# A change to a kernel

A Trainium2 kernel in Tile. Each change is traced through the code before it is run; then its result is given, and at the end why.

## The inputs

From the reference program:

~~~python
D_MODEL = 1024
BATCH = 1
SEQ = 512
DEPTH = 1
CTX_LEN = 256
GRID_W = 64
W_BRANCH = D_MODEL
N_BRANCH = 3
LRU_BLOCKS = 8
LRU_BW = W_BRANCH // LRU_BLOCKS
LRU_C = 8.0
CONV_W = 4
DIFF_HEAD_DIM = 64
DIFF_V_DIM = 2 * DIFF_HEAD_DIM
DIFF_HEADS = W_BRANCH // DIFF_V_DIM
SGU_GROUPS = 8
CHUNK = 128
Q_BLOCK = 128
ROPE_BASE = 10000.0
LN_EPS = 1e-5
RMS_EPS = 1e-5
D_IN = 9 * W_BRANCH + N_BRANCH * D_MODEL
SPLIT_POINTS = tuple(W_BRANCH * i for i in range(1, 10))
f32 = jnp.float32
kernel_name = "hybrid_rglru_diffattn_sgu_diffusion_block"
_first_inputs = setup_inputs
_narrow_inputs = setup_inputs
~~~

The reference program's inputs, by name, type and shape:

~~~text
x: float32 [1, 512, 1024]
c: float32 [1, 1024]
ctx: float32 [1, 256, 1024]
c_ctx: float32 [1024]
w_ada: float32 [1, 1024, 3072]
b_ada: float32 [1, 3072]
w_in: float32 [1, 1024, 12288]
b_in: float32 [1, 12288]
conv_w: float32 [1, 4, 1024]
conv_b: float32 [1, 1024]
lru_wa: float32 [1, 2, 8, 128, 128]
lru_ba: float32 [1, 2, 1024]
lru_wx: float32 [1, 2, 8, 128, 128]
lru_bx: float32 [1, 2, 1024]
lru_lambda: float32 [1, 2, 1024]
diff_lambda: float32 [1, 4, 64]
diff_norm_g: float32 [1, 128]
sgu_ln_g: float32 [1, 1024]
sgu_ln_b: float32 [1, 1024]
sgu_w: float32 [1, 8, 128, 128]
sgu_b: float32 [1, 8, 128]
w_branch: float32 [1, 3, 1024, 1024]
w_out: float32 [1, 1024, 1024]
ln_g: float32 [1, 1024]
ln_b: float32 [1, 1024]
~~~

## The kernel

This version passes the check below. Parts that the changes do not touch are left out, as marked.

~~~python
from contextlib import ExitStack
import numpy as np
import concourse.bass as bass
import concourse.tile as tile
from concourse import mybir
from concourse.masks import make_identity
from concourse._compat import with_exitstack
F32 = mybir.dt.float32
F32R = mybir.dt.float32r
AF = mybir.ActivationFunctionType
ALU = mybir.AluOpType
PSUM = bass.MemoryType.PSUM
P = 128
D = 1024
KT = 8
T = 512
TC = 256
TA = T + TC
H = 8
CW = 256
ALPHA = 2.0 ** 0.25
EPS = 1e-5
@with_exitstack
def block_kernel(ctx, tc, x, c, cctx_in, c_ctx, w_ada, b_ada, w_in, b_in, conv_w, conv_b,
# ... lines 25 to 28 left out
    V, S, G, PE = nc.vector, nc.scalar, nc.gpsimd, nc.tensor
    def f(ap):
        return ap.bitcast(F32)
    ctx.enter_context(tc.manual_schedule())
    cp = ctx.enter_context(tc.tile_pool(name="cp", bufs=1))
    gp = ctx.enter_context(tc.tile_pool(name="gp", bufs=1))
    wp = ctx.enter_context(tc.tile_pool(name="wp", bufs=2))
    acc = ctx.enter_context(tc.tile_pool(name="acc", bufs=2, space=PSUM))
    big = ctx.enter_context(tc.tile_pool(name="big", bufs=3, space=PSUM))
    def acc_t(name):
        return acc.tile([P, 512], F32, tag="acc", name=name)
    def big_t(name):
        return big.tile([P, 1024], F32, tag="big", name=name)
    def split(dst_h, dst_l, src):
        S.copy(dst_h, src)
        V.tensor_tensor(dst_l, src, f(dst_h), ALU.subtract)
    def mm3(ps, A, B, asl, bsl, first=True, last=True):
        n = len(asl)
        for i in range(n):
            ah, al = A[0][asl[i]], A[1][asl[i]]
            bh, bl = B[0][bsl[i]], B[1][bsl[i]]
            PE.matmul(ps, ah, bh, start=(first and i == 0), stop=False)
            PE.matmul(ps, ah, bl, start=False, stop=False)
            PE.matmul(ps, al, bh, start=False, stop=(last and i == n - 1))
    def proj_cm(ps, W, X, n0, n1, ks=range(KT)):
        mm3(ps, W, X, [np.s_[:, k, :] for k in ks], [np.s_[:, k, n0:n1] for k in ks],
            0 in ks, KT - 1 in ks)
    def proj_tm(ps, X, tt, W, ks=range(KT)):
        mm3(ps, X, W, [np.s_[:, k, tt * P:(tt + 1) * P] for k in ks],
            [np.s_[:, k, :] for k in ks], 0 in ks, KT - 1 in ks)
    reqs, pieces, raws, parts = [], [], {}, {}
    state = {"dma": 0, "conv": 0, "use": 0, "alloc": 0, "lo": G}
    def want(kind, src, c0):
        i = len(reqs)
        reqs.append((kind, src, c0, 1 if kind == "cm" else 2))
        pieces.extend([(i, 0)] if kind == "cm" else [(i, 0), (i, 1)])
    def w_dma():
        if state["dma"] >= len(pieces):
            return
        i, part = pieces[state["dma"]]
        kind, src, c0, _ = reqs[i]
        if kind == "cm":
            raw = wp.tile([P, KT, P], F32, tag="raw", bufs=3, name=f"raw{i}")
            nc.sync.dma_start(raw, src[:, c0:c0 + P].rearrange("(k p) c -> p k c", p=P))
        else:
            raw = wp.tile([P, KT // 2, CW], F32, tag="raw", bufs=3, name=f"raw{i}_{part}")
            nc.sync.dma_start(raw, src[part * 512:part * 512 + 512, c0:c0 + CW]
                              .rearrange("(k p) c -> p k c", p=P))
        raws[state["dma"]] = raw
        state["dma"] += 1
    def w_conv():
        j = state["conv"]
        i, part = pieces[j]
        kind = reqs[i][0]
        if kind == "cm":
            t = wp.tile([P, 2, KT, P], F32R, tag="w", bufs=4, name=f"w{i}")
            parts[i] = (t[:, 0], t[:, 1])
            h, l = parts[i]
        else:
            if part == 0:
                parts[i] = tuple(wp.tile([P, KT, CW], F32R, tag="w", bufs=4, name=f"w{i}{n}")
                                 for n in "hl")
            h, l = (t[:, 4 * part:4 * part + 4] for t in parts[i])
        if part == 0:
            state["alloc"] += reqs[i][3]
        S.copy(h, raws[j])
        state["lo"].tensor_tensor(l, raws[j], f(h), ALU.subtract)
        state["conv"] += 1
        w_dma()
    def pump(n=1):
        for _ in range(n):
            if state["conv"] >= len(pieces):
                return
            i, part = pieces[state["conv"]]
            held = sum(r[3] for r in reqs[:max(state["use"] - 1, 0)])
            if part == 0 and state["alloc"] + reqs[i][3] - held > 4:
                return
            w_conv()
    def w_next():
        i = state["use"]
        state["use"] += 1
        while state["conv"] < len(pieces) and pieces[state["conv"]][0] <= i:
            w_conv()
        return parts[i]
    win = w_in[0]
    def want_qk(h):
        want("cm", win, 3 * D + h * P)
        want("cm", win, 2 * D + h * P)
    def want_v(p):
        want("tm", win, 4 * D + p * CW)
    def want_gb(p):
        want("cm", win, 5 * D + 2 * p * P)
        want("cm", win, 5 * D + (2 * p + 1) * P)
    plan = [[("v0", 0), ("v1", 0), ("gb", 0)], [("qk", 2), ("v0", 1)], [("v1", 1), ("qk", 3)],
            [("qk", 4), ("gb", 1)], [("qk", 5), ("v0", 2)], [("v1", 2), ("qk", 6)],
            [("qk", 7), ("v0", 3)], [("v1", 3), ("gb", 2)]]
    want_qk(0)
    want_qk(1)
    for blk in plan + [[("gb", 3)]]:
        for kind, i in blk:
            {"qk": want_qk, "v0": want_v, "v1": lambda i: None, "gb": want_gb}[kind](i)
    want("cm", win, 0)
    for g in range(8):
        if g < 7:
            want("cm", win, (g + 1) * P)
        want("cm", win, 10 * D + g * P)
        want("cm", w_branch[0, 1], g * P)
    for g in range(8):
        want("cm", win, D + g * P)
    for j in range(4):
        want("tm", win, 7 * D + j * CW)
    for g in range(8):
        want("cm", win, 9 * D + g * P)
        want("cm", w_branch[0, 0], g * P)
    for j in range(4):
        want("tm", win, 6 * D + j * CW)
    for g in range(8):
        want("cm", win, 8 * D + g * P)
    for g in range(8):
        want("cm", win, 11 * D + g * P)
    for g in range(8):
        want("cm", w_branch[0, 2], g * P)
    for j in range(4):
        want("tm", w_out[0], j * CW)
    ident = cp.tile([P, P], F32, name="ident")
    make_identity(nc, ident)
    ones = cp.tile([P, P], F32, name="ones")
    V.memset(ones, 1.0 / P)
    epst = cp.tile([P, 1], F32, name="epst")
    V.memset(epst, EPS)
    tiny = cp.tile([P, 1], F32, name="tiny")
    V.memset(tiny, 2.0 ** -100)
    sc16 = cp.tile([P, 16], F32, name="sc16")
    colA = cp.tile([P, P], F32, name="colA")
    colB = cp.tile([P, P], F32, name="colB")
    colC = cp.tile([P, P], F32, name="colC")
    mods = cp.tile([P, 4, KT], F32, name="mods")
    gcol = cp.tile([P, 1], F32, name="gcol")
    nlam = cp.tile([P, 1], F32, name="nlam")
    n8sp = cp.tile([P, 16], F32, name="n8sp")
    p8sp = cp.tile([P, 16], F32, name="p8sp")
    xh = gp.tile([P, 2, KT, T], F32R, tag="x", name="xhl")
    X = (xh[:, 0], xh[:, 1])
    chl = gp.tile([P, 2, KT, TC], F32R, tag="c", name="chl")
    C = (chl[:, 0], chl[:, 1])
    def bcol(t):
        return colC[:, t:t + 1]
    pre = {}
    with tc.tile_pool(name="hd", bufs=1) as hd:
        rowA = hd.tile([P, P], F32, name="rowA")
        V.memset(rowA, 0.0)
        nc.sync.dma_start(rowA[0:8, :], c[0].rearrange("(k p) -> k p", p=P))
        nc.sync.dma_start(rowA[8:16, :], c_ctx.rearrange("(k p) -> k p", p=P))
        nc.sync.dma_start(rowA[16:40, :], b_ada[0].rearrange("(k p) -> k p", p=P))
        w32 = hd.tile([P, KT, 32], F32, name="w32")
        V.memset(w32, 0.0)
        rowB = hd.tile([P, P], F32, name="rowB")
        rowC = hd.tile([P, P], F32, name="rowC")
        V.memset(rowB, 0.0)
        V.memset(rowC, 0.0)
        xtok = hd.tile([P, 4, D], F32, name="xtok")
        ctok = hd.tile([P, 2, D], F32, name="ctok")
        dl = hd.tile([P, 4, 64], F32, name="dl")
        adaw = {}
        def load_ada(r):
            for c0 in (256 * r, 1024 + 256 * r):
                t = hd.tile([P, KT, 256], F32, tag="ada", bufs=5, name=f"ada{c0}")
                nc.sync.dma_start(t, w_ada[0][:, c0:c0 + 256].rearrange("(k p) c -> p k c", p=P))
                adaw[c0] = t
        for tt in range(4):
            nc.sync.dma_start(xtok[:, tt], x[0, tt * P:(tt + 1) * P, :])
        load_ada(0)
        w_dma()
        w_dma()
        w_dma()
        for tt in range(2):
            nc.sync.dma_start(ctok[:, tt], cctx_in[0, tt * P:(tt + 1) * P, :])
        load_ada(1)
        tb = big_t("tcolA")
        PE.transpose(tb[:, 0:P], rowA, ident)
        V.tensor_copy(colA, tb[:, 0:P])
        sg = hd.tile([P, 16], F32, name="sg16")
        S.activation(sg, colA[:, 0:16], AF.Sigmoid)
        V.tensor_tensor(sc16, sg, colA[:, 0:16], ALU.mult)
        V.tensor_copy(w32[:, :, 0], sc16[:, 0:8])
        V.tensor_copy(w32[:, :, 1], sc16[:, 8:16])
        xT = gp.tile([P, KT, T], F32, tag="h", name="xT")
        cT = hd.tile([P, KT, TC], F32, name="cT")
        def to_cm(tt):
            tb = big_t(f"tx{tt}")
            src = xtok[:, tt] if tt < 4 else ctok[:, tt - 4]
            for k in range(KT):
                PE.transpose(tb[:, k * P:(k + 1) * P], src[:, k * P:(k + 1) * P], ident)
            tbv = tb.rearrange("p (k t) -> p k t", k=KT)
            if tt < 4:
                dst = xT[:, :, tt * P:(tt + 1) * P]
            else:
                dst = cT[:, :, (tt - 4) * P:(tt - 3) * P]
            V.tensor_copy(dst[:, 0:4], tbv[:, 0:4])
            S.copy(dst[:, 4:8], tbv[:, 4:8])
        adas = {}
        def ada_mm(r):
            ps = acc_t(f"ada{r}")
            for k in range(KT):
                for j in range(4):
                    c0 = 256 * r + (1024 if j >= 2 else 0)
                    PE.matmul(ps[32 * j:32 * j + 32, 0:P], w32[:, k, :],
                              adaw[c0][:, k, (j % 2) * P:(j % 2) * P + P],
                              start=(k == 0), stop=(k == KT - 1), tile_position=(0, 32 * j))
            sb = hd.tile([P, P], F32, tag="adas", bufs=2, name=f"adas{r}")
            V.tensor_copy(sb, ps[:, 0:P])
            adas[r] = sb
        def ada_cols(r):
            tp = acc_t(f"adat{r}")
            PE.transpose(tp[:, 0:P], adas[r], ident)
            tv = tp[:, 0:P].rearrange("p (t j i) -> p t j i", t=2, j=2)
            for i in range(2):
                for sc in range(2):
                    o = 16 + 8 * sc + 2 * r
                    V.scalar_tensor_tensor(mods[:, 2 * i + sc, 2 * r:2 * r + 2], tv[:, sc, :, i],
                                           float(sc), colA[:, o:o + 2], op0=ALU.add, op1=ALU.add)
        def modulate(r, i):
            src, dst, n = ((xT, xh, T), (cT, chl, TC))[i]
            ks = (2 * r, 2 * r + 1)
            xms = []
            for k in ks:
                xm = hd.tile([P, n], F32, tag=f"xm{i}", bufs=2, name=f"xm{i}_{k}")
                V.tensor_scalar(xm, src[:, k, :], mods[:, 2 * i + 1, k:k + 1],
                                mods[:, 2 * i, k:k + 1], op0=ALU.mult, op1=ALU.add)
                xms.append(xm)
            for k, xm in zip(ks, xms):
                S.copy(dst[:, 0, k, :], xm)
            for k, xm in zip(ks, xms):
                (V if i == 0 else G).tensor_tensor(dst[:, 1, k, :], xm, f(dst[:, 0, k, :]),
                                                   ALU.subtract)
        for tt in range(4):
            to_cm(tt)
        ada_mm(0)
        w_conv()
        w_conv()
        w_conv()
        ada_cols(0)
        modulate(0, 0)
        to_cm(4)
        to_cm(5)
        modulate(0, 1)
        w_conv()
        state["use"] = 4
        bks = [big_t(f"pre{i}") for i in range(3)]
        for h in range(2):
            pre["k", h], pre["q", h] = bks[h][:, 0:512], bks[h][:, 512:1024]
            pre["kc", h] = bks[2][:, 512 * h:512 * h + TC]
        for r in range(4):
            ks = range(2 * r, 2 * r + 2)
            proj_cm(pre["k", 0], parts[0], X, 0, T, ks)
            if r < 3:
                ada_mm(r + 1)
            proj_cm(pre["q", 0], parts[1], X, 0, T, ks)
            if r < 3:
                ada_cols(r + 1)
                modulate(r + 1, 0)
                modulate(r + 1, 1)
                if r < 2:
                    load_ada(r + 2)
            proj_cm(pre["k", 1], parts[2], X, 0, T, ks)
            proj_cm(pre["q", 1], parts[3], X, 0, T, ks)
            for h in range(2):
                proj_cm(pre["kc", h], parts[2 * h], C, 0, TC, ks)
        bi = b_in[0].rearrange("(k p) -> k p", p=P)
        nc.sync.dma_start(rowC[0:96, :], bi)
        nc.sync.dma_start(rowB[104:105, :], diff_norm_g)
        nc.sync.dma_start(dl, diff_lambda[0].rearrange("r d -> (r d)").partition_broadcast(P))
        nc.sync.dma_start(rowB[72:88, :], lru_lambda[0].rearrange("d (k p) -> (d k) p", p=P))
        nc.sync.dma_start(rowB[0:32, :], conv_w[0].rearrange("j (k p) -> (j k) p", p=P))
        nc.sync.dma_start(rowB[32:40, :], conv_b[0].rearrange("(k p) -> k p", p=P))
        nc.sync.dma_start(rowB[40:56, :], lru_ba[0].rearrange("d (k p) -> (d k) p", p=P))
        nc.sync.dma_start(rowB[56:72, :], lru_bx[0].rearrange("d (k p) -> (d k) p", p=P))
        nc.sync.dma_start(rowB[88:96, :], sgu_b[0])
        tb = acc_t("tcolB")
        PE.transpose(tb[:, 0:P], rowC, ident)
        PE.transpose(tb[:, P:2 * P], rowB, ident)
        V.tensor_copy(colC, tb[:, 0:P])
        V.tensor_copy(colB, tb[:, P:2 * P])
        pr = hd.tile([P, 2, 64], F32, name="pr")
        V.tensor_tensor(pr, dl[:, 0:4:2, :], dl[:, 1:4:2, :], ALU.mult)
        l2 = hd.tile([P, 2], F32, name="l2")
        V.tensor_reduce(l2, pr, mybir.AxisListType.X, ALU.add)
        e2 = hd.tile([P, 2], F32, name="e2")
        S.preload_act_table_set("natural_log_exp_and_others")
        S.activation(e2, l2, AF.Exp)
        V.scalar_tensor_tensor(nlam, e2[:, 1:2], -(0.8 - 0.6), e2[:, 0:1], op0=ALU.add,
                               op1=ALU.subtract)
        V.tensor_scalar(gcol, colB[:, 104:105], 1.0 - (0.8 - 0.6), None, op0=ALU.mult)
    sp16 = {n: cp.tile([P, 16], F32, name="sp" + n) for n in ("ab", "mx", "y", "z", "z2", "q")}
    def softplus():
        lam = colB[:, 72:88]
        ab, mx, y, z, z2, q = (sp16[n] for n in ("ab", "mx", "y", "z", "z2", "q"))
        V.tensor_scalar(ab, lam, -1.0, None, op0=ALU.mult)
        V.tensor_scalar(mx, ab, 0.0, None, op0=ALU.max)
        V.tensor_tensor(ab, ab, lam, ALU.max)
        S.activation(y, ab, AF.Exp, scale=-1.0)
        V.tensor_scalar(z, y, 2.0, None, op0=ALU.add)
        V.reciprocal(z, z)
        V.tensor_tensor(z, z, y, ALU.mult)
        V.tensor_tensor(z2, z, z, ALU.mult)
        V.memset(q, 2.0 / 19)
        for n in range(17, 0, -2):
            V.tensor_tensor(q, q, z2, ALU.mult)
            V.tensor_scalar(q, q, 2.0 / n, None, op0=ALU.add)
        V.tensor_tensor(q, q, z, ALU.mult)
        V.tensor_tensor(q, q, mx, ALU.add)
        V.tensor_scalar(p8sp, q, 8.0, None, op0=ALU.mult)
        V.tensor_scalar(n8sp, q, -8.0, None, op0=ALU.mult)
    ob = gp.tile([P, H, T], F32, tag="h", name="ob")
    shmask = [(i + 16) % 32 for i in range(32)]
    at = tc.alloc_tile_pool(name="at", bufs=1, reuse_waits="tile")
    ropc = at.tile([P, T], F32, name="ropc")
    rops = at.tile([P, T], F32, name="rops")
    nc.sync.dma_start(ropc, rope_c)
    nc.sync.dma_start(rops, rope_s)
    vhl, qds, kds, sbs = {}, {}, {}, {}
    chores = []
    def chore(cost, tag, fn):
        chores.append((cost, tag, fn))
    def drain(budget):
        while chores and budget > 0:
            cost, _, fn = chores.pop(0)
            budget -= cost
            fn()
    def drain_tag(tag):
        while any(t == tag for _, t, _ in chores):
            chores.pop(0)[2]()
    zq = []
    def z_evac(ps, b, name):
        if name in ("k1", "q1"):
            z = ob[:, 6 + (name == "q1"), :]
            S.activation(z, ps, AF.Identity, bias=b)
            return z
        if len(zq) >= 2:
            drain_tag(zq.pop(0))
        z = at.tile([P, T], F32, tag="z", bufs=2, name="z" + name)
        S.activation(z, ps, AF.Identity, bias=b)
        zq.append(name)
        return z
    def rope(z, name):
        t = {}
        def c0():
            t[0] = at.tile([P, T], F32, tag="t1", bufs=1, name="t1" + name)
            V.stream_shuffle(t[0], z, shmask)
        chore(0.6, name, c0)
        chore(0.6, name, lambda: V.tensor_tensor(z, z, ropc, ALU.mult))
        chore(0.6, name, lambda: V.tensor_tensor(t[0], t[0], rops, ALU.mult))
        chore(0.6, name, lambda: V.tensor_tensor(z, z, t[0], ALU.add))
    def q_evac(h, ps):
        n = f"q{h}"
        z = z_evac(ps, bcol(16 + h), n)
        rope(z, n)
        qd = at.tile([P, 4, T], F32R, tag="qd", bufs=2, name="qd" + n)
        qds[h] = qd
        def fin(m):
            a, b = slice(64 * m, 64 * m + 64), slice(64 - 64 * m, 128 - 64 * m)
            V.tensor_scalar(qd[a, 2 * m, :], z[a], 0.125, None, op0=ALU.mult)
            V.scalar_tensor_tensor(qd[a, 2 * m + 1, :], z[a], 0.125, f(qd[a, 2 * m, :]),
                                   op0=ALU.mult, op1=ALU.subtract)
            G.dma_start(qd[b, 2 * m:2 * m + 2, :], qd[a, 2 * m:2 * m + 2, :])
        chore(0.9, n, lambda: fin(0))
        chore(0.9, n, lambda: fin(1))
    def k_split(kd, z, sl, m):
        a, b = slice(64 * m, 64 * m + 64), slice(64 - 64 * m, 128 - 64 * m)
        V.tensor_copy(kd[a, m, sl], z[a])
        V.tensor_tensor(kd[b, m, sl], z[a], f(kd[a, m, sl]), ALU.subtract)
    def k_evac(h, ps):
        n = f"k{h}"
        z = z_evac(ps, bcol(24 + h), n)
        rope(z, n)
        kds[h] = at.tile([P, 2, TA], F32R, tag="kd", bufs=2, name="kd" + n)
        for m in range(2):
            chore(0.9, n, lambda m=m: k_split(kds[h], z, slice(0, T), m))
    def kc_evac(h, ps):
        drain_tag(f"c{h - 1}")
        zc = at.tile([P, TC], F32, tag="zc", bufs=1, name=f"zc{h}")
        S.activation(zc, ps, AF.Identity, bias=bcol(24 + h))
        for m in range(2):
            chore(0.5, f"c{h}", lambda m=m: k_split(kds[h], zc, slice(T, TA), m))
    def v_alloc(p):
        bv = at.tile([P, CW], F32, tag="bv", bufs=1, name=f"bv{p}")
        nc.sync.dma_start(bv, b_in[0, 4 * D + p * CW:4 * D + (p + 1) * CW].partition_broadcast(P))
        for h in (2 * p, 2 * p + 1):
            vhl[h] = (at.tile([P, 6, P], F32R, tag="vh", bufs=3, name=f"vh{h}"),
                      at.tile([P, 6, P], F32R, tag="vl", bufs=3, name=f"vl{h}"))
        vhl["b", p] = bv
    def v_evac(p, tt, ps):
        vt = at.tile([P, CW], F32, tag="vt", bufs=1, name=f"vt{p}_{tt}")
        V.tensor_tensor(vt, ps, vhl["b", p], ALU.add)
        for hh in range(2):
            vh, vl = vhl[2 * p + hh]
            S.copy(vh[:, tt, :], vt[:, hh * P:(hh + 1) * P])
            G.tensor_tensor(vl[:, tt, :], vt[:, hh * P:(hh + 1) * P], f(vh[:, tt, :]),
                            ALU.subtract)
    def v_group(p, W, tt):
        ps = acc_t(f"v{p}_{tt}")
        if tt < 4:
            proj_tm(ps[:, 0:CW], X, tt, W)
        else:
            proj_tm(ps[:, 0:CW], C, tt - 4, W)
        pump()
        v_evac(p, tt, ps[:, 0:CW])
    def ob_gate(h):
        G.tensor_tensor(ob[:, h, :], ob[:, h, :], sbs[h], ALU.mult)
    done = set()
    def units(kind, i):
        W = {}
        if kind == "qk":
            def u0():
                W[0] = w_next()
                ps = acc_t(f"k{i}")
                proj_cm(ps, W[0], X, 0, T)
                pump()
                k_evac(i, ps)
            def u1():
                ps = acc_t(f"kc{i}")
                proj_cm(ps[:, 0:TC], W[0], C, 0, TC)
                pump()
                kc_evac(i, ps[:, 0:TC])
            def u2():
                ps = acc_t(f"q{i}")
                proj_cm(ps, w_next(), X, 0, T)
                pump()
                q_evac(i, ps)
            return [(5.2, u0), (2.6, u1), (5.2, u2)]
        if kind in ("v0", "v1"):
            def mk(tt):
                def u():
                    if tt == 0:
                        vhl["w", i] = w_next()
                        v_alloc(i)
                    v_group(i, vhl["w", i], tt)
                return u
            return [(2.6, mk(tt)) for tt in (range(3) if kind == "v0" else range(3, 6))]
        pss = []
        def g0(hh):
            ps = acc_t(f"gb{i}{hh}")
            proj_cm(ps, w_next(), X, 0, T)
            pump()
            pss.append(ps)
            if hh == 0:
                return
            for j in range(2):
                h = 2 * i + j
                sg = at.tile([P, T], F32, tag="sg", bufs=3, name=f"sgb{h}")
                S.activation(sg, pss[j], AF.Sigmoid, bias=bcol(40 + h))
                V.scalar_tensor_tensor(sg, pss[j], bcol(40 + h), sg, op0=ALU.add, op1=ALU.mult)
                sbs[h] = sg
                if h in done:
                    ob_gate(h)
            S.preload_act_table_set("natural_log_exp_and_others")
        return [(5.2, lambda: g0(0)), (5.2, lambda: g0(1))]
    for h in range(2):
        k_evac(h, pre["k", h])
        q_evac(h, pre["q", h])
        kc_evac(h, pre["kc", h])
        if h == 0:
            drain(99)
    es, sms, wts = {}, {}, {}
    def scores(i):
        h, qt = divmod(i, 4)
        for t in (f"q{h}", f"k{h}", f"c{h}"):
            drain_tag(t)
        qs = slice(qt * P, (qt + 1) * P)
        sps = []
        for m in range(2):
            sp = big_t(f"s{i}_{m}")
            for sl in (slice(0, 512), slice(512, TA)):
                for j in range(2):
                    PE.matmul(sp[:, sl], qds[h][:, 2 * m + j, qs], kds[h][:, m, sl],
                              start=(j == 0), stop=(j == 1))
            sps.append(sp)
        return sps
    def softmax(i, sps):
        sm = at.tile([P, 2], F32, tag="sm", bufs=2, name=f"sm{i}")
        mxn = at.tile([P, 2], F32, tag="mxn", bufs=2, name=f"mxn{i}")
        es[i] = []
        for m in range(2):
            V.tensor_reduce(mxn[:, m:m + 1], sps[m][:, 0:TA], mybir.AxisListType.X, ALU.max,
                            negate=True)
            e = sps[1][:, 0:TA]
            if m == 0:
                e = at.tile([P, TA], F32, tag="e0", bufs=2, name=f"e0_{i}")
            S.activation(e, sps[m][:, 0:TA], AF.Exp, bias=mxn[:, m:m + 1], accum_out=sm[:, m:m + 1])
            es[i].append(e)
        sms[i] = sm
    def combine(i):
        sm, (e0, e1) = sms[i], es[i]
        V.reciprocal(sm, sm)
        V.tensor_tensor(sm[:, 1:2], sm[:, 1:2], nlam, ALU.mult)
        V.tensor_scalar(e0, e0, sm[:, 0:1], None, op0=ALU.mult)
        V.scalar_tensor_tensor(e0, e1, sm[:, 1:2], e0, op0=ALU.mult, op1=ALU.add)
    def transp(i):
        tp = big_t(f"t{i}")
        for kt in range(6):
            PE.transpose(tp[:, kt * P:(kt + 1) * P], es[i][0][:, kt * P:(kt + 1) * P], ident)
        return tp
    def wt_split(i, tp):
        h, qt = divmod(i, 4)
        if qt == 0:
            wts[h] = (at.tile([P, 6, T], F32R, tag="wth", name=f"wth{h}"),
                      at.tile([P, 6, T], F32R, tag="wtl", name=f"wtl{h}"))
        qs = slice(qt * P, (qt + 1) * P)
        split(wts[h][0][:, :, qs], wts[h][1][:, :, qs],
              tp[:, 0:TA].rearrange("p (k q) -> p k q", k=6))
    def values(h):
        ps = acc_t(f"o{h}")
        ix = [np.s_[:, kt, :] for kt in range(6)]
        mm3(ps, vhl[h], wts[h], ix, ix)
        sq = at.tile([P, T], F32, tag="sg", bufs=3, name=f"sq{h}")
        S.activation(sq, ps, AF.Square)
        V.tensor_scalar(ob[:, h, :], ps, gcol, None, op0=ALU.mult)
        return sq
    def rms(h, sq):
        pm = acc_t(f"ms{h}")
        PE.matmul(pm, ones, sq, start=True, stop=True)
        S.activation(sq, pm, AF.Ln, bias=epst)
        S.activation(sq, sq, AF.Exp, scale=-0.5)
        G.tensor_tensor(ob[:, h, :], ob[:, h, :], sq, ALU.mult)
        done.add(h)
        if h in sbs:
            ob_gate(h)
    def after_scores(i, sqs):
        h, qt = divmod(i, 4)
        if qt == 0 and h > 0:
            sqs.append((h - 1, values(h - 1)))
        wt_split(i, transp(i))
    def finish(sqs):
        while sqs:
            rms(*sqs.pop(0))
    sqs = []
    for i in range(4 * H):
        h, qt = divmod(i, 4)
        if qt == 0:
            todo = [u for kind, j in plan[h] for u in units(kind, j)]
            total, spent = sum(t for t, _ in todo), 0.0
        softmax(i, scores(i))
        drain(2.0)
        n = 0
        while n == 0 or (todo and (spent < total * (qt + 1) / 4 - 0.1 or qt == 3)):
            if todo:
                t, u = todo.pop(0)
                spent += t
                u()
            if n == 0:
                if i > 0:
                    after_scores(i - 1, sqs)
                combine(i)
                drain(2.5)
            else:
                finish(sqs)
                drain(1.0)
            n += 1
        finish(sqs)
        if i == 0:
            softplus()
        pump()
    todo = units("gb", 3)
    todo.pop(0)[1]()
    after_scores(31, sqs)
    todo.pop(0)[1]()
    sqs.append((7, values(7)))
    ps0 = acc_t("xa0")
    W = w_next()
    proj_cm(ps0, W, X, 0, T)
    pump()
    finish(sqs)
    ps1 = acc_t("xac0")
    proj_cm(ps1[:, 0:TC], W, C, 0, TC)
    at.release()
    g2 = ctx.enter_context(tc.tile_pool(name="g2", bufs=1, reuse_waits="tile"))
    hs = g2.tile([P, 2, KT, T], F32R, tag="hs", name="hsB")
    ha = g2.tile([P, H, T], F32, tag="h2", name="ha")
    HS = (hs[:, 0], hs[:, 1])
    lr = tc.alloc_tile_pool(name="lr", bufs=1, reuse_waits="tile")
    NJ = T + 2 + TC
    lraw, lws, xcs, xhl2, RIA = {}, {}, {}, {}, {}
    def lru_dma(g):
        wl = lr.tile([P, 4, P], F32, tag="lw", bufs=1, name=f"lw{g}")
        for j, w in enumerate((lru_wa, lru_wx)):
            nc.sync.dma_start(wl[:, j:4:2, :], w[0, :, g].rearrange("d p q -> p d q"))
        lraw[g] = wl
    def lru_w(g):
        lwh = lr.tile([P, 4, P], F32R, tag="lwh", bufs=1, name=f"lwh{g}")
        lwl = lr.tile([P, 4, P], F32R, tag="lwl", bufs=1, name=f"lwl{g}")
        S.copy(lwh, lraw[g])
        G.tensor_tensor(lwl, lraw[g], f(lwh), ALU.subtract)
        lws[g] = (lwh, lwl)
        if g < 7:
            lru_dma(g + 1)
    pad = lr.tile([P, 773], F32, name="pad")
    for a, b in ((0, 2), (514, 516), (772, 773)):
        V.memset(pad[:, a:b], 0.0)
    def conv_in(g, ps0, ps1):
        V.tensor_scalar(pad[:, 2:514], ps0, bcol(g), None, op0=ALU.add)
        V.tensor_scalar(pad[:, 516:772], ps1[:, 0:TC], bcol(g), None, op0=ALU.add)
    def conv(g):
        xc = lr.tile([P, NJ], F32, tag="xc", bufs=2, name=f"xc{g}")
        V.tensor_scalar(xc, pad[:, 0:NJ], colB[:, g:g + 1], colB[:, 32 + g:33 + g],
                        op0=ALU.mult, op1=ALU.add)
        for jj in range(1, 4):
            V.scalar_tensor_tensor(xc, pad[:, jj:jj + NJ], colB[:, 8 * jj + g:8 * jj + g + 1], xc,
                                   op0=ALU.mult, op1=ALU.add)
        xcs[g] = xc
    def conv_split(g):
        xch = lr.tile([P, NJ], F32R, tag="xch", bufs=1, name=f"xch{g}")
        xcl = lr.tile([P, NJ], F32R, tag="xcl", bufs=1, name=f"xcl{g}")
        S.copy(xch, xcs[g])
        G.tensor_tensor(xcl, xcs[g], f(xch), ALU.subtract)
        xhl2[g] = (xch, xcl)
    def blockdiag(g):
        RI = []
        for d in range(2):
            for w, bc in ((0, 40), (1, 56)):
# ... lines 648 to 650 left out
                t = lr.tile([P, NJ], F32, tag=f"ri{w}", bufs=2, name=f"rt{g}{d}{w}")
# ... lines 652 to 654 left out
        R, I = [RI[0], RI[2]], [RI[1], RI[3]]
        A = []
        for d in range(2):
            G.tensor_tensor(I[d], I[d], xcs[g], ALU.mult)
        for d in range(2):
            a = lr.tile([P, NJ], F32, tag="a", bufs=2, name=f"a{g}{d}")
# ... lines 661 to 663 left out
        for d in range(2):
            a2 = lr.tile([P, NJ], F32, tag="a2", bufs=1, name=f"a2{g}{d}")
# ... lines 666 to 668 left out
    def lru_sqrt(g):
        for r in RIA[g][0]:
            S.activation(r, r, AF.Sqrt, bias=tiny)
    def lru_scan(g):
        R, I, A = RIA[g]
# ... lines 674 to 693 left out
    for g in range(8):
        if g < 7:
            W = w_next()
# ... lines 697 to 707 left out
        if g == 0:
            for h in range(8):
                split(hs[:, 0, h, :], hs[:, 1, h, :], ob[:, h, :])
            macc = gp.tile([P, KT, T], F32, tag="h", name="macc")
        ps = acc_t(f"gt1{g}")
        proj_cm(ps, w_next(), X, 0, T)
        pump()
        sgm = lr.tile([P, T], F32, tag="sgm", bufs=1, name=f"sgm1{g}")
        S.activation(sgm, ps, AF.Sigmoid, bias=bcol(80 + g))
# ... lines 717 to 720 left out
        ps = acc_t(f"y1{g}")
# ... lines 722 to 731 left out
    sp = tc.alloc_tile_pool(name="sp", bufs=1, reuse_waits="tile")
    def silu_gate(col0, hsrc, hset, name, ps=None, before=None):
        for g in range(8):
# ... lines 735 to 740 left out
            sg = sp.tile([P, T], F32, tag="sg", bufs=2, name=f"sg{name}{g}")
# ... lines 742 to 747 left out
    hsA = g2.tile([P, 2, KT, T], F32R, tag="hs", name="hsA")
    silu_gate(1, lambda g: ha[:, g, :], hsA, "ga", ps=ps0)
    def bcast(src, name):
        t = sp.tile([P, D], F32, tag="bc", bufs=2, name=name)
        nc.sync.dma_start(t, src.partition_broadcast(P))
        return t
    def proj_tokens(dst, bias, name):
        for j in range(4):
            W = w_next()
            for tt in range(4):
                ps = acc_t(f"{name}{j}_{tt}")
                proj_tm(ps[:, 0:CW], X, tt, W)
                pump()
                V.tensor_tensor(dst[:, tt, j * CW:(j + 1) * CW], ps[:, 0:CW],
                                bias[:, j * CW:(j + 1) * CW], ALU.add)
    vz = sp.tile([P, 4, D], F32, name="vz")
    proj_tokens(vz, bcast(b_in[0, 7 * D:8 * D], "bvv"), "sv")
    lg = bcast(sgu_ln_g[0], "lg")
    lb = bcast(sgu_ln_b[0], "lb")
    mv = sp.tile([P, 4, 2], F32, name="mv")
    rs = sp.tile([P, 4], F32, name="rs")
    def ln_stats():
        for tt in range(4):
            st = sp.tile([P, 2, 6], F32, tag="st", bufs=2, name=f"st{tt}")
            for i in range(2):
                V.bn_stats(st[:, i, :], vz[:, tt, i * 512:(i + 1) * 512])
            V.bn_aggr(mv[:, tt, :], st)
        S.activation(rs, mv[:, :, 1], AF.Sqrt, bias=epst)
        V.reciprocal(rs, rs)
    def ln_apply(tt):
        V.tensor_scalar(vz[:, tt, :], vz[:, tt, :], mv[:, tt, 0:1], rs[:, tt:tt + 1],
                        op0=ALU.subtract, op1=ALU.mult)
        V.tensor_tensor(vz[:, tt, :], vz[:, tt, :], lg, ALU.mult)
        V.tensor_tensor(vz[:, tt, :], vz[:, tt, :], lb, ALU.add)
    wss = []
    def sgu_w_prep(g):
        ws = sp.tile([P, P], F32, tag="ws", bufs=3, name=f"ws{g}")
        nc.sync.dma_start(ws, sgu_w[0, g])
        tp = big_t(f"wst{g}")
        PE.transpose(tp[:, 0:P], ws, ident)
        wsh = sp.tile([P, P], F32R, tag=f"wsh{g}", name=f"wsh{g}")
        wsl = sp.tile([P, P], F32R, tag=f"wsl{g}", name=f"wsl{g}")
        split(wsh, wsl, tp[:, 0:P])
        wss.append((wsh, wsl))
    ln_stats()
    for g in range(8):
        ps = acc_t(f"gt0{g}")
        proj_cm(ps, w_next(), X, 0, T)
        pump()
        sgm = sp.tile([P, T], F32, tag="sg", bufs=2, name=f"sgm0{g}")
        S.activation(sgm, ps, AF.Sigmoid, bias=bcol(72 + g))
        ps = acc_t(f"y0{g}")
        proj_cm(ps, w_next(), (hsA[:, 0], hsA[:, 1]), 0, T)
        pump()
        V.tensor_tensor(sgm, ps, sgm, ALU.mult)
# ... lines 803 to 806 left out
    u = gp.tile([P, 4, D], F32, tag="c", name="u")
    proj_tokens(u, bcast(b_in[0, 6 * D:7 * D], "bu"), "u")
    def sgu_mm(g):
        vnh = sp.tile([P, 4, P], F32R, tag="vnh", bufs=1, name=f"vnh{g}")
        vnl = sp.tile([P, 4, P], F32R, tag="vnl", bufs=1, name=f"vnl{g}")
        gs = slice(g * P, (g + 1) * P)
        split(vnh, vnl, vz[:, :, gs])
        ps = big_t(f"sgu{g}")[:, 0:T].rearrange("p (n c) -> p n c", n=4)
        mm3(ps, wss[g], (vnh, vnl), [np.s_[:, :]], [np.s_[:, :, :]])
        V.scalar_tensor_tensor(u[:, :, gs], ps, colB[:, 88 + g:89 + g], u[:, :, gs], op0=ALU.add,
                               op1=ALU.mult)
    sut = {}
    def su_before(g):
        if g < 7:
            sgu_mm(g + 1)
        tp = big_t(f"su{g}")
        for tt in range(4):
            PE.transpose(tp[:, tt * P:(tt + 1) * P], u[:, tt, g * P:(g + 1) * P], ident)
        sut[g] = tp[:, 0:T]
    sgu_mm(0)
    hsC = g2.tile([P, 2, KT, T], F32R, tag="hs", name="hsC")
    silu_gate(8, lambda g: sut[g], hsC, "gc", before=su_before)
    sgc = g2.tile([P, KT, T], F32, tag="h2", name="sgc")
    for g in range(8):
        ps = acc_t(f"gt2{g}")
# ... lines 832 to 835 left out
    op = ctx.enter_context(tc.tile_pool(name="op", bufs=1, reuse_waits="tile"))
    lg = op.tile([P, D], F32, name="lgo")
    nc.sync.dma_start(lg, ln_g[0].partition_broadcast(P))
    lb = op.tile([P, D], F32, name="lbo")
    nc.sync.dma_start(lb, ln_b[0].partition_broadcast(P))
    gt = op.tile([P, D], F32, name="gt")
    nc.sync.dma_start(gt, b_ada[0, 2 * D:3 * D].partition_broadcast(P))
    adg = {}
    w32 = op.tile([P, KT, 32], F32, name="w32o")
    V.memset(w32, 0.0)
    V.tensor_copy(w32[:, :, 0], sc16[:, 0:8])
    def gate_load(r):
        for j in range(4):
            c0 = 2 * D + j * 256 + r * P
            t = op.tile([P, KT, P], F32, tag=f"adg{j}", name=f"adg{r}{j}")
            nc.sync.dma_start(t, w_ada[0][:, c0:c0 + P].rearrange("(k p) c -> p k c", p=P))
            adg[j] = t
    def gate_row(r):
        ps = big_t(f"gr{r}")
        for k in range(KT):
            for j in range(4):
                PE.matmul(ps[32 * j:32 * j + 32, 0:P], w32[:, k, :], adg[j][:, k, :],
                          start=(k == 0), stop=(k == KT - 1), tile_position=(0, 32 * j))
        sb = op.tile([P, P], F32, tag="grs", bufs=2, name=f"grs{r}")
        V.tensor_copy(sb, ps[:, 0:P])
        gb = op.tile([P, 4, P], F32, tag="grb", bufs=1, name=f"grb{r}")
        for j in range(4):
            G.partition_broadcast(gb[:, j, :], sb[32 * j:32 * j + 1, :])
        gv = gt.rearrange("p (j r c) -> p j r c", j=4, r=2)[:, :, r, :]
        V.tensor_tensor(gv, gv, gb, ALU.add)
    gate_load(0)
    xr = gp.tile([P, 4, D], F32, tag="c", name="xr")
    mhl = gp.tile([P, 2, KT, T], F32R, tag="x", name="mhl")
    for g in range(8):
        ps = acc_t(f"y2{g}")
        proj_cm(ps, w_next(), (hsC[:, 0], hsC[:, 1]), 0, T)
        pump()
        V.tensor_tensor(sgc[:, g, :], ps, sgc[:, g, :], ALU.mult)
        V.tensor_tensor(macc[:, g, :], macc[:, g, :], sgc[:, g, :], ALU.add)
        split(mhl[:, 0, g, :], mhl[:, 1, g, :], macc[:, g, :])
        if g == 1:
            nc.sync.dma_start(xr, x[0].rearrange("(t p) d -> p t d", p=P))
        if g == 2:
            gate_row(0)
            gate_load(1)
        if g == 5:
            gate_row(1)
    M = (mhl[:, 0], mhl[:, 1])
    def outp(tt, j, W):
        ps = acc_t(f"out{tt}_{j}")
        proj_tm(ps[:, 0:CW], M, tt, W)
        pump()
        cs = slice(j * CW, (j + 1) * CW)
        tm = op.tile([P, CW], F32, tag="tm", bufs=2, name=f"tm{tt}_{j}")
        V.tensor_tensor(tm, ps[:, 0:CW], gt[:, cs], ALU.mult)
        V.scalar_tensor_tensor(xr[:, tt, cs], xr[:, tt, cs], ALPHA, tm, op0=ALU.mult, op1=ALU.add)
    for j in range(2):
        W = w_next()
        for tt in range(4):
            outp(tt, j, W)
    W2 = w_next()
    W3 = w_next()
    for tt in range(4):
        outp(tt, 2, W2)
        outp(tt, 3, W3)
        st = op.tile([P, 2, 6], F32, tag="sto", bufs=2, name=f"sto{tt}")
        for i in range(2):
            V.bn_stats(st[:, i, :], xr[:, tt, i * 512:(i + 1) * 512])
        mv = op.tile([P, 2], F32, tag="mvo", bufs=2, name=f"mvo{tt}")
        V.bn_aggr(mv, st)
        rs = op.tile([P, 1], F32, tag="rso", bufs=2, name=f"rso{tt}")
        S.activation(rs, mv[:, 1:2], AF.Sqrt, bias=epst)
        V.reciprocal(rs, rs)
        V.tensor_scalar(xr[:, tt, :], xr[:, tt, :], mv[:, 0:1], rs, op0=ALU.subtract,
                        op1=ALU.mult)
        V.tensor_tensor(xr[:, tt, :], xr[:, tt, :], lg, ALU.mult)
        V.tensor_tensor(xr[:, tt, :], xr[:, tt, :], lb, ALU.add)
        nc.sync.dma_start(out[0, tt * P:(tt + 1) * P, :], xr[:, tt, :])
_INS = ["x", "c", "ctx", "c_ctx", "w_ada", "b_ada", "w_in", "b_in", "conv_w", "conv_b",
        "lru_wa", "lru_ba", "lru_wx", "lru_bx", "lru_lambda", "diff_lambda", "diff_norm_g",
        "sgu_ln_g", "sgu_ln_b", "sgu_w", "sgu_b", "w_branch", "w_out", "ln_g", "ln_b"]
_OUTS = [((1, T, D), "float32")]
def _rope_tables():
# ... lines 919 to 925 left out
    for p in range(P):
        a, half, k = (p // 32) % 2, (p // 16) % 2, p % 16
        ang = (row if a == 0 else col) * freqs[k]
        cs[p] = np.cos(ang)
        sn[p] = np.sin(ang) if half else -np.sin(ang)
    return cs, sn
def kernel(**inputs):
    import concourse.bacc as _bacc
# ... lines 934 to 940 left out
    for name, a in given.items():
        arrays[f"in_{name}_dram"] = a
        args.append(nc.dram_tensor(f"in_{name}_dram", a.shape, _mybir.dt.from_np(a.dtype),
                                   kind="ExternalInput").ap())
    for i, (shape, dtype) in enumerate(_OUTS):
        dt = _mybir.dt.from_np(np.dtype(dtype))
        args.append(nc.dram_tensor(f"out_{i}_dram", shape, dt, kind="ExternalOutput").ap())
# ... lines 948 to 952 left out
~~~

## The check

Each version is built for the chip and then run in the instruction-level simulator with its race detector on. The run must end, and the outputs must be finite and agree with the reference within bounds. A version can fail by a data race, a semaphore race, a deadlock, NaN or inf, wrong values, a read of memory that it has not written, or a refusal by the build. The simulator fills memory that was never written with NaN and refuses most reads of bytes that still belong to an earlier tile. Tile gives a tile its slot at its first write; tiles of one tag take their slots in the order in which the code first writes them, while other ready work may be reordered; a deadlock over slots is found when the kernel is built.

## Change 1, to the kernel above

~~~diff
--- before.py
+++ after.py
@@ -119,11 +119,12 @@
     def want_gb(p):
         want("cm", win, 5 * D + 2 * p * P)
         want("cm", win, 5 * D + (2 * p + 1) * P)
-    plan = [[("v0", 0), ("v1", 0), ("gb", 0)], [("qk", 2), ("v0", 1)], [("v1", 1), ("qk", 3)],
-            [("qk", 4), ("gb", 1)], [("qk", 5), ("v0", 2)], [("v1", 2), ("qk", 6)],
-            [("qk", 7), ("v0", 3)], [("v1", 3), ("gb", 2)]]
+    plan = [[("gb", 0)], [("qk", 2), ("v0", 1)], [("qk", 3), ("v1", 1)], [("qk", 4), ("v0", 2)],
+            [("qk", 5), ("v1", 2)], [("qk", 6), ("gb", 1)], [("qk", 7), ("v0", 3)],
+            [("v1", 3), ("gb", 2)]]
     want_qk(0)
     want_qk(1)
+    want_v(0)
     for blk in plan + [[("gb", 3)]]:
         for kind, i in blk:
             {"qk": want_qk, "v0": want_v, "v1": lambda i: None, "gb": want_gb}[kind](i)
@@ -175,6 +176,8 @@
         return colC[:, t:t + 1]
     pre = {}
     with tc.tile_pool(name="hd", bufs=1) as hd:
+        xtok = hd.tile([P, 4, D], F32, name="xtok")
+        ctok = hd.tile([P, 2, D], F32, name="ctok")
         rowA = hd.tile([P, P], F32, name="rowA")
         V.memset(rowA, 0.0)
         nc.sync.dma_start(rowA[0:8, :], c[0].rearrange("(k p) -> k p", p=P))
@@ -186,13 +189,11 @@
         rowC = hd.tile([P, P], F32, name="rowC")
         V.memset(rowB, 0.0)
         V.memset(rowC, 0.0)
-        xtok = hd.tile([P, 4, D], F32, name="xtok")
-        ctok = hd.tile([P, 2, D], F32, name="ctok")
         dl = hd.tile([P, 4, 64], F32, name="dl")
         adaw = {}
         def load_ada(r):
             for c0 in (256 * r, 1024 + 256 * r):
-                t = hd.tile([P, KT, 256], F32, tag="ada", bufs=5, name=f"ada{c0}")
+                t = hd.tile([P, KT, 256], F32, tag="ada", bufs=6, name=f"ada{c0}")
                 nc.sync.dma_start(t, w_ada[0][:, c0:c0 + 256].rearrange("(k p) c -> p k c", p=P))
                 adaw[c0] = t
         for tt in range(4):
@@ -200,10 +201,21 @@
         load_ada(0)
         w_dma()
         w_dma()
-        w_dma()
         for tt in range(2):
             nc.sync.dma_start(ctok[:, tt], cctx_in[0, tt * P:(tt + 1) * P, :])
         load_ada(1)
+        w_dma()
+        load_ada(2)
+        bi = b_in[0].rearrange("(k p) -> k p", p=P)
+        nc.sync.dma_start(rowC[0:96, :], bi)
+        nc.sync.dma_start(rowB[104:105, :], diff_norm_g)
+        nc.sync.dma_start(dl, diff_lambda[0].rearrange("r d -> (r d)").partition_broadcast(P))
+        nc.sync.dma_start(rowB[72:88, :], lru_lambda[0].rearrange("d (k p) -> (d k) p", p=P))
+        nc.sync.dma_start(rowB[0:32, :], conv_w[0].rearrange("j (k p) -> (j k) p", p=P))
+        nc.sync.dma_start(rowB[32:40, :], conv_b[0].rearrange("(k p) -> k p", p=P))
+        nc.sync.dma_start(rowB[40:56, :], lru_ba[0].rearrange("d (k p) -> (d k) p", p=P))
+        nc.sync.dma_start(rowB[56:72, :], lru_bx[0].rearrange("d (k p) -> (d k) p", p=P))
+        nc.sync.dma_start(rowB[88:96, :], sgu_b[0])
         tb = big_t("tcolA")
         PE.transpose(tb[:, 0:P], rowA, ident)
         V.tensor_copy(colA, tb[:, 0:P])
@@ -264,15 +276,15 @@
         for tt in range(4):
             to_cm(tt)
         ada_mm(0)
+        ada_cols(0)
+        state["lo"] = V
         w_conv()
         w_conv()
-        w_conv()
-        ada_cols(0)
+        load_ada(3)
         modulate(0, 0)
         to_cm(4)
         to_cm(5)
         modulate(0, 1)
-        w_conv()
         state["use"] = 4
         bks = [big_t(f"pre{i}") for i in range(3)]
         for h in range(2):
@@ -281,29 +293,23 @@
         for r in range(4):
             ks = range(2 * r, 2 * r + 2)
             proj_cm(pre["k", 0], parts[0], X, 0, T, ks)
-            if r < 3:
+            proj_cm(pre["q", 0], parts[1], X, 0, T, ks)
+            if r == 3:
+                proj_cm(pre["kc", 0], parts[0], C, 0, TC, ks)
+            else:
                 ada_mm(r + 1)
-            proj_cm(pre["q", 0], parts[1], X, 0, T, ks)
+            if r == 0:
+                w_conv()
+                w_conv()
+            proj_cm(pre["k", 1], parts[2], X, 0, T, ks)
             if r < 3:
                 ada_cols(r + 1)
                 modulate(r + 1, 0)
                 modulate(r + 1, 1)
-                if r < 2:
-                    load_ada(r + 2)
-            proj_cm(pre["k", 1], parts[2], X, 0, T, ks)
             proj_cm(pre["q", 1], parts[3], X, 0, T, ks)
-            for h in range(2):
-                proj_cm(pre["kc", h], parts[2 * h], C, 0, TC, ks)
-        bi = b_in[0].rearrange("(k p) -> k p", p=P)
-        nc.sync.dma_start(rowC[0:96, :], bi)
-        nc.sync.dma_start(rowB[104:105, :], diff_norm_g)
-        nc.sync.dma_start(dl, diff_lambda[0].rearrange("r d -> (r d)").partition_broadcast(P))
-        nc.sync.dma_start(rowB[72:88, :], lru_lambda[0].rearrange("d (k p) -> (d k) p", p=P))
-        nc.sync.dma_start(rowB[0:32, :], conv_w[0].rearrange("j (k p) -> (j k) p", p=P))
-        nc.sync.dma_start(rowB[32:40, :], conv_b[0].rearrange("(k p) -> k p", p=P))
-        nc.sync.dma_start(rowB[40:56, :], lru_ba[0].rearrange("d (k p) -> (d k) p", p=P))
-        nc.sync.dma_start(rowB[56:72, :], lru_bx[0].rearrange("d (k p) -> (d k) p", p=P))
-        nc.sync.dma_start(rowB[88:96, :], sgu_b[0])
+            if r < 3:
+                proj_cm(pre["kc", 0], parts[0], C, 0, TC, ks)
+            proj_cm(pre["kc", 1], parts[2], C, 0, TC, ks)
         tb = acc_t("tcolB")
         PE.transpose(tb[:, 0:P], rowC, ident)
         PE.transpose(tb[:, P:2 * P], rowB, ident)
@@ -488,7 +494,13 @@
         q_evac(h, pre["q", h])
         kc_evac(h, pre["kc", h])
         if h == 0:
+            w_conv()
+            w_conv()
             drain(99)
+    state["lo"] = G
+    for kind in ("v0", "v1"):
+        for _, u in units(kind, 0):
+            u()
     es, sms, wts = {}, {}, {}
     def scores(i):
         h, qt = divmod(i, 4)
@@ -576,9 +588,9 @@
                 spent += t
                 u()
             if n == 0:
+                combine(i)
                 if i > 0:
                     after_scores(i - 1, sqs)
-                combine(i)
                 drain(2.5)
             else:
                 finish(sqs)
@@ -780,9 +792,10 @@
         V.tensor_tensor(vz[:, tt, :], vz[:, tt, :], lg, ALU.mult)
         V.tensor_tensor(vz[:, tt, :], vz[:, tt, :], lb, ALU.add)
     wss = []
+    wsall = sp.tile([P, 8, P], F32, name="wsall")
+    nc.sync.dma_start(wsall, sgu_w[0].rearrange("g p q -> p g q"))
     def sgu_w_prep(g):
-        ws = sp.tile([P, P], F32, tag="ws", bufs=3, name=f"ws{g}")
-        nc.sync.dma_start(ws, sgu_w[0, g])
+        ws = wsall[:, g, :]
         tp = big_t(f"wst{g}")
         PE.transpose(tp[:, 0:P], ws, ident)
         wsh = sp.tile([P, P], F32R, tag=f"wsh{g}", name=f"wsh{g}")
@@ -881,6 +894,7 @@
         if g == 5:
             gate_row(1)
     M = (mhl[:, 0], mhl[:, 1])
+    sto = op.tile([P, 4, 3, 6], F32, name="sto")
     def outp(tt, j, W):
         ps = acc_t(f"out{tt}_{j}")
         proj_tm(ps[:, 0:CW], M, tt, W)
@@ -893,23 +907,28 @@
         W = w_next()
         for tt in range(4):
             outp(tt, j, W)
+            if j == 1:
+                V.bn_stats(sto[:, tt, 0, :], xr[:, tt, 0:512])
     W2 = w_next()
     W3 = w_next()
+    cut = 768
     for tt in range(4):
         outp(tt, 2, W2)
         outp(tt, 3, W3)
-        st = op.tile([P, 2, 6], F32, tag="sto", bufs=2, name=f"sto{tt}")
-        for i in range(2):
-            V.bn_stats(st[:, i, :], xr[:, tt, i * 512:(i + 1) * 512])
+        V.bn_stats(sto[:, tt, 1, :], xr[:, tt, 512:1024])
         mv = op.tile([P, 2], F32, tag="mvo", bufs=2, name=f"mvo{tt}")
-        V.bn_aggr(mv, st)
+        V.bn_aggr(mv, sto[:, tt, 0:2, :])
         rs = op.tile([P, 1], F32, tag="rso", bufs=2, name=f"rso{tt}")
         S.activation(rs, mv[:, 1:2], AF.Sqrt, bias=epst)
         V.reciprocal(rs, rs)
-        V.tensor_scalar(xr[:, tt, :], xr[:, tt, :], mv[:, 0:1], rs, op0=ALU.subtract,
-                        op1=ALU.mult)
-        V.tensor_tensor(xr[:, tt, :], xr[:, tt, :], lg, ALU.mult)
-        V.tensor_tensor(xr[:, tt, :], xr[:, tt, :], lb, ALU.add)
+        nm = op.tile([P, 1], F32, tag="nmo", bufs=2, name=f"nmo{tt}")
+        V.scalar_tensor_tensor(nm, mv[:, 0:1], -1.0, rs, op0=ALU.mult, op1=ALU.mult)
+        a, b = xr[:, tt, 0:cut], xr[:, tt, cut:D]
+        S.activation(b, b, AF.Identity, bias=nm, scale=rs)
+        G.tensor_tensor(b, b, lg[:, cut:D], ALU.mult)
+        G.tensor_tensor(b, b, lb[:, cut:D], ALU.add)
+        V.scalar_tensor_tensor(a, a, mv[:, 0:1], lg[:, 0:cut], op0=ALU.subtract, op1=ALU.mult)
+        V.scalar_tensor_tensor(a, a, rs, lb[:, 0:cut], op0=ALU.mult, op1=ALU.add)
         nc.sync.dma_start(out[0, tt * P:(tt + 1) * P, :], xr[:, tt, :])
 _INS = ["x", "c", "ctx", "c_ctx", "w_ada", "b_ada", "w_in", "b_in", "conv_w", "conv_b",
         "lru_wa", "lru_ba", "lru_wx", "lru_bx", "lru_lambda", "diff_lambda", "diff_norm_g",
~~~

### Trace

1. The diff, hunk by hunk.
- `plan` and `want_v(0)`: order of weight requests and units; tag `w` (4 slots), `raw`, `vh`/`vl`, `acc`.
- `hd` pool: `xtok`/`ctok` moved up; `ada` bufs 5 to 6.
- Loads: the third `w_dma()` later, `load_ada(2)` early, `rowB`/`rowC`/`dl` DMAs early.
- Prologue: `ada_cols(0)` before the conversions, `state["lo"] = V`, two `w_conv` instead of four, `load_ada(3)`.
- r-loop: order of `ada_mm`, `kc` products and the other two `w_conv`.
- After head 0's evacuations: two `w_conv`; after both heads' evacuations: all of value pair 0.
- Attention loop: `combine(i)` before `after_scores(i-1)`.
- `wsall`: one DMA for all `sgu_w`.
- Tail: `sto`, fused layer norm, `G` and `S` on columns 768..1023.

2. Space while `hd` is open, in bytes. `cp`: about 3400 with padding. `gp`: 32768 + 16384 + 16384 = 65536. `wp`: 3*4096 + 4*8192 = 45056. `hd`: 16384 + 8192 + 3*512 + 1024 + 1024 + 6*8192 + 64 + 8192 + 1024 + 4096 + 2048 + 512 and a few small ones, about 93300. Sum about 207300. The Trainium skill's SBUF page leaves about 208 KiB = 212992 usable per partition, so it fits.

3. Early DMAs. Does a memset come after the data? `V.memset(rowB, 0.0)` and `V.memset(rowC, 0.0)` stand before the `nc.sync.dma_start(rowC[0:96, :], bi)` group. The write order is memset, then load, and Tile tracks it. `load_ada(0..2)` fills six slots; `load_ada(3)` reuses the two of r=0, whose reader `ada_mm(0)` is already issued.

4. r-loop. `parts[2]`, `parts[3]` are converted at r=0 before `proj_cm(pre["k", 1], ...)`. `mods` for block r+1 come from `ada_cols(r + 1)` and X from `modulate(r + 1, ...)`, both in trip r. The groups of `kc` 0 and 1 lie in columns 0:256 and 512:768 of `bks[2]`, two banks, so no start clears the other's bits. In trip 3, kc0 goes early using C block 3, written in trip 2. All right.

5. The weight ring. Requests now: i0..i3 = k0,q0,k1,q1; i4 = v0 (two slots); i5,i6 = gb0; i7,i8 = qk2; i9 = v pair 1 (two slots); i10,i11 = qk3; i12,i13 = qk4; i14 = v pair 2. Slots before each: c(4)=4, c(5)=6, c(7)=8, c(8)=9, c(9)=10, c(10)=12, c(11)=13, c(12)=14, c(14)=16. Use order matches request order, so `w_next` hands out the right tiles.

6. What does `pump` regard as free? `held = sum(r[3] for r in reqs[:max(state["use"] - 1, 0)])` counts everything before the last used request as released. Before, `v1` followed `v0` with no `w_next` between them. Now block 2 is `[("qk", 3), ("v1", 1)]`: i10 and i11 are taken while `vhl["w", 1]` (i9) still has readers to come. Question: does a conversion get issued before those readers?

7. Counting by hand. After the prologue: alloc=4, then two `w_conv` make i4, alloc=6. Value pair 0: use=5, held=4, limit 8; i5 and i6 are converted, alloc=8.
Block 0: i=0, `g0(0)`: use=6, held=6, i7 gives 9; trailing `pump()` gives i8, 10. i=1: use=7, held=7, i9 would give 12 > 11, refused.
Block 1 (total 20.8): i=4, u0: use=8, held=8, i9 part 0, alloc=12; trailing pump part 1. i=5: u1 refused; u2: use=9, held=9, i10, alloc=13. i=6, first v0 unit: use=10, held=10, i11, alloc=14. i=7: the other two, nothing more fits.
Block 2: i=8, u0 of qk3: use=11, held=c(10)=12. 14+1-12 = 3, so i12 is converted, alloc=15. Live at that point: i9 (2 slots, read by `v1`), i10 (read again by u1), i11. All four slots are occupied.

8. Can i12 still get a slot? Its `S.copy(h, raws[j])` waits, and ScalarE is strictly in order, so `k_evac(3, ps)` waits too. TensorE goes on: `transp(7)` takes the third `big` slot. `scores(9)` takes the slots of s8_0 (exp already issued) and s8_1 (freed by `combine(8)`, which now precedes the V part of `wt_split(7)`). Then u1's kc3 product takes the other `acc` slot. That is i10's last read, so i10's slot can go to i12. This conversion alone does not close a cycle if slots are given out dynamically.

9. The next conversion. After u0 spent = 5.2, which is not below 5.1, so the inner loop ends and the trailing `pump()` of i=8 runs: use=11, held=12, 15+1-12 = 4, not above 4. i13 is converted. Live: i9 (2), i11, i12. A slot can come only from i11 (q3 product, u2), or from i9 (`v1` units, later still), or i12 (qk4, later still).
On ScalarE the copy for i13 stands before `softmax(9)` and before `kc_evac(3, ...)`.

10. Does TensorE reach the q3 product? Its order in i=9: `scores(9)`, kc3 (u1), then `after_scores(8, sqs)`: 8 = 4*2, qt=0, h=2, so `values(1)` with `acc_t("o1")`, then `transp(8)`, then u2 with `acc_t("q3")`. `acc` has bufs=2. k3's bank is freed by `z_evac` (before the i13 copy), and o1 takes it. kc3's bank is freed by `S.activation(zc, ps, ...)`, which is behind the i13 copy. o1's cannot be freed before `S.activation(sq, ps, AF.Square)`, also behind it. So q3 has no `acc` slot.
The cycle: i13's copy on S waits for a `w` slot; i11's last reader, the q3 product, waits for an `acc` slot; both `acc` slots wait for S instructions behind i13's copy. The `v1` reads of i9 are behind q3 on TensorE. In-order queues under `manual_schedule` leave no other way out.

11. Can reordering break it? Tiles of a tag are first written in code order, so q3 cannot overtake kc3 or o1 in `acc`, nor can i13 be passed in `w`. Were slots decided strictly in program order, i12 would already be stuck. The cycle holds on either reading.

12. Remaining places. `combine(i)` earlier: `es[i]` is written by `softmax(i)` before it. `wsall` is loaded before `sgu_w_prep`. `sto[:, tt, 0:2, :]` is fully written by the two `bn_stats`; the tail algebra is (x-mean)*rs*lg+lb in both column parts, and the G operands are in SBUF. The partly unseen `silu_gate`, `blockdiag` and `lru_scan` have no part in the cycle.

13. Weighing: the only fault found is the pump accounting, which treats i9 as released once qk3 is used. It arises on every schedule and closes a cycle of `w` and `acc` slots at i=8..9. Forecast: a deadlock over slots, found while building.

Verdict before the run: it deadlocks (chance of passing: 4 in 100).

### Result

The version deadlocked.

~~~text
DeadlockException: Deadlock detected!
Tile w13_1579 (needed by I-1580, InstTensorCopy from kernel.py::94) is waiting for a slot of tag 'w' of pool 'wp' (bufs=4); all of that tag's slots are held by w11_1390, w12_1551, w9h_1175, w9l_1176.
Tile raw15_1582 (needed by I-1583, InstDMACopy from kernel.py::72) is waiting for a slot of tag 'raw' of pool 'wp' (bufs=3); all of that tag's slots are held by raw13_1323, raw14_0_1393, raw14_1_1554.
Tile q3_1671 (needed by I-1672, InstMatmult from kernel.py::50) is waiting for a slot of tag 'acc' of pool 'acc' (bufs=2); all of that tag's slots are held by kc3_1603, o1_1634.
If the tiles on a line above must be live at the same time, raise bufs= for their tag or give some of them another tag.
  line 967, in kernel: with _tile.TileContext(nc) as tc:
~~~

## Trying a fix

Steps 6 to 10 found this. w13_1579 is i13's conversion; w9h and w9l are value pair 1, counted as released while "v1" still reads them; q3_1671 waits behind kc3 and o1. Both "v1" entries must precede their "qk"; block 4 repeats block 2's slip.

~~~diff
--- before.py
+++ after.py
@@ -120,6 +120,6 @@
         want("cm", win, 5 * D + 2 * p * P)
         want("cm", win, 5 * D + (2 * p + 1) * P)
-    plan = [[("gb", 0)], [("qk", 2), ("v0", 1)], [("qk", 3), ("v1", 1)], [("qk", 4), ("v0", 2)],
-            [("qk", 5), ("v1", 2)], [("qk", 6), ("gb", 1)], [("qk", 7), ("v0", 3)],
+    plan = [[("gb", 0)], [("qk", 2), ("v0", 1)], [("v1", 1), ("qk", 3)], [("qk", 4), ("v0", 2)],
+            [("v1", 2), ("qk", 5)], [("qk", 6), ("gb", 1)], [("qk", 7), ("v0", 3)],
             [("v1", 3), ("gb", 2)]]
     want_qk(0)
~~~

"v1" makes no request, so request order stays. In block 2 the count is 14+1-10 = 5 during the "v1" units, so i12 is refused; i12 and i13 fit only after qk3's first w_next, when pair 1 has been read. Block 4 counts alike. The vh ring still holds at most three heads, and q3 and q5 still come before their scores. The remaining risk is a fault in the prologue or tail that the build stop hid. Chance of passing: 88 in 100.

The patched version passed the check.

The run confirms that the build gets through and the check passes with "v1" before "qk" in blocks 2 and 4; the patched version was not run on a chip, and block 4's swap was not tested alone. The patch cures the fault for the check. It gives up only those two unit orders. The "must precede" is too strong: by the same count, correcting `held` in `pump` should also do, though no run shown tests it, and that line still relies on the plan's order.

## Why change 1 failed

The rule is in the code: `pump` counts every request before the last one taken as released. That is right only when the last read of each such tile is issued before `pump` next admits a conversion by that count. The tail takes `W2` and `W3` with two calls in a row and reads `W2` afterwards, which is harmless because no request is left to convert. In the passing kernel, `v1` followed `v0` with no `w_next` between them, so the value pair had no reader left when the count released it. The patch restores that order for pairs 1 and 2.

On a chip. The build stops while the instructions are being ordered, so no program exists and nothing reaches a chip.

The trace in hindsight. Steps 6 to 10 decided it, and they hold: the message names the same holders that they derived. A recount of the allocations (12, 13, 14, 15, 16) and of held (8, 9, 10, 12) agrees. Step 11 left open whether w12 would already be stuck; the message settles that, since w12 holds a slot and w13 waits. The raw15 line was not traced but adds no second cause. The build of the failing version stopped before the new tail arithmetic and the moved loads could run; they ran in the patched version, and it passed.

To carry over. When a change reorders units that share a prefetched weight ring, recount at each `w_next` which earlier tiles still have readers, because a release count based on the use index, such as `held` here, can be relied on only if each tile counted as released has had its last read issued before the count admits another conversion.
